# A change to a kernel

A Trainium2 kernel in Tile for eight cores. Each change is traced through the code before it is run; then its result is given, and at the end why.

## The inputs

From the reference program:

~~~python
D_MODEL = 1024
BATCH = 1
SEQ = 512
DEPTH = 2
HEAD_DIM = 64
N_HEADS = D_MODEL // HEAD_DIM
A_KV_HEADS = 4
CMP_BLOCK = 32
CMP_STRIDE = 16
CMP_HIDDEN = 256
SEL_BLOCK = 64
N_SELECT = 16
WINDOW_A = 512
QUERY_BLOCK = 128
B_KV_HEADS = 2
WINDOW_B = 128
N_A_LAYERS = max(1, DEPTH // 2)
D_FF = 2816
CONV_WIDTH = 3
ROPE_THETA = 10000.0
EPS = 1e-6
NEG = -1e30
FORCE = 1e6
A_SPLIT = [N_HEADS * HEAD_DIM] + [A_KV_HEADS * HEAD_DIM] * 6 + [3 * N_HEADS]
A_IN_COLS = sum(A_SPLIT)
kernel_name = 'hybrid_nsa_swa_sink_yoco_convffn'
_drawn_inputs = setup_float32
def setup_float32(seed: int = 0) -> dict:
    key = jax.random.key(0)
    ks = jax.random.split(key, 18)
    d = D_MODEL
    n_a = N_A_LAYERS
    n_b = DEPTH - N_A_LAYERS
    f32 = jnp.float32
    def w(k, shape, fan_in):
        return jax.random.normal(k, shape, f32) * (fan_in ** -0.5)
    def gain(k, shape):
        return 1.0 + 0.02 * jax.random.normal(k, shape, f32)
    return {
        'x': jax.random.normal(ks[0], (BATCH, SEQ, d), f32),
        'norm_attn': gain(ks[1], (DEPTH, d)),
        'norm_ffn': gain(ks[2], (DEPTH, d)),
        'a_w_in': w(ks[3], (n_a, d, A_IN_COLS), d),
        'a_cmp_pos': 0.1 * jax.random.normal(ks[4], (n_a, 2, CMP_BLOCK, HEAD_DIM), f32),
        'a_cmp_w1': w(ks[5], (n_a, 2, CMP_BLOCK * HEAD_DIM, CMP_HIDDEN), CMP_BLOCK * HEAD_DIM),
        'a_cmp_w2': w(ks[6], (n_a, 2, CMP_HIDDEN, HEAD_DIM), CMP_HIDDEN),
        'a_w_out': w(ks[7], (n_a, d, d), d),
        'kv_norm': gain(ks[8], (d,)),
        'b_w_kv': w(ks[9], (d, 2 * B_KV_HEADS * HEAD_DIM), d),
        'b_w_q': w(ks[10], (n_b, d, d), d),
        'b_sinks': jax.random.normal(ks[11], (n_b, N_HEADS), f32),
        'b_w_out': w(ks[12], (n_b, d, d), d),
        'ffn_w_in': w(ks[13], (DEPTH, d, 2 * D_FF), d),
        'ffn_conv_w': w(ks[14], (DEPTH, CONV_WIDTH, 2 * D_FF), CONV_WIDTH),
        'ffn_conv_b': 0.02 * jax.random.normal(ks[15], (DEPTH, 2 * D_FF), f32),
        'ffn_w_out': w(ks[16], (DEPTH, D_FF, d), D_FF),
        'final_norm': gain(ks[17], (d,)),
    }
def setup_float32(seed=0):
    import zlib
    import numpy as np
    out = dict(_drawn_inputs(seed))
    spreads = {}
    factors = {'norm_attn': 7.632,
     'norm_ffn': 2.674,
     'kv_norm': 8.0,
     'b_sinks': 31.344,
     'ffn_conv_b': 2.68,
     'final_norm': 8.248}
    for name, (base, spread) in spreads.items():
        noise = np.random.default_rng([zlib.crc32(name.encode()), seed]).standard_normal(out[name].shape)
        drawn = base * np.exp(spread * noise) if base else spread * noise
        out[name] = jnp.asarray(drawn.astype(out[name].dtype))
    for name, factor in factors.items():
        out[name] = (out[name] * factor).astype(out[name].dtype)
    return out
def setup_inputs():
    return {k: jnp.asarray(v).astype(jnp.bfloat16) for k, v in setup_float32(0).items()}
~~~

## The kernel

This version passes the check below.

~~~python
from contextlib import ExitStack
import numpy as np
import ml_dtypes
import concourse.bass as bass
from concourse import mybir
dt = mybir.dt
ALU = mybir.AluOpType
AF = mybir.ActivationFunctionType
AX = mybir.AxisListType
BF, F16, F32 = dt.bfloat16, dt.float16, dt.float32
P = 128
T = 4
NCH = 2
CT = T // NCH
TK = CT * 16
CW = CT * 128
G8 = [list(range(8))]
NEG = -1e30
EPS = 1e-6
RS = 64.0 / 9.0
MT = [(0, 128), (128, 128), (256, 96)]
def input_shard_spec():
    return {}
def _tables():
    half = 32
    inv = np.float32(10000.0) ** (-np.arange(half, dtype=np.float32) / np.float32(half))
    ang = np.arange(512, dtype=np.float32)[:, None] * inv[None, :]
    cos = np.cos(ang).astype(np.float32).reshape(4, 128, 32).transpose(1, 0, 2)
    sin = np.sin(ang).astype(np.float32).reshape(4, 128, 32).transpose(1, 0, 2)
    sins = np.concatenate([-sin, sin], axis=2)
    cang = (np.arange(32, dtype=np.float32) * 16 + 31)[:, None] * inv[None, :]
    ccos = np.zeros((128, 32), np.float32)
    csin = np.zeros((128, 64), np.float32)
    ccos[:32] = 0.5 * np.cos(cang)
    csin[:32, :32] = -0.5 * np.sin(cang)
    csin[:32, 32:] = 0.5 * np.sin(cang)
    row = (np.arange(128) >= 31).astype(np.float32)[:, None]
    ident = np.eye(128, dtype=np.float32)
    c32 = np.concatenate(
        [cos.reshape(128, 128), sins.reshape(128, 256), ccos, csin, row, ident], axis=1
    )
    q = np.arange(128)[:, None]
    k = np.arange(128)[None, :]
    prev = np.where(k > q, 0.0, NEG)
    cur = np.where(k <= q, 0.0, NEG)
    cm = np.zeros((128, 4, 32))
    for t in range(4):
        e = np.arange(32)[None, :] * 16 + 31
        cm[:, t, :] = np.where(e <= t * 128 + q, 0.0, NEG)
    bfm = np.concatenate([ident, prev, cur, cm.reshape(128, 128)], axis=1).astype(ml_dtypes.bfloat16)
    sel = (np.arange(128)[:, None] % 16 == np.arange(16)[None, :]).astype(np.float16)
    f16m = np.concatenate([ident.astype(np.float16), sel], axis=1)
    c16 = np.concatenate([bfm, f16m.view(ml_dtypes.bfloat16)], axis=1)
    return np.ascontiguousarray(c32), np.ascontiguousarray(c16)
def kernel(tc, ins, outs):
    nc = tc.nc
    V, S, PE, PO, SY = nc.vector, nc.scalar, nc.tensor, nc.gpsimd, nc.sync
    dbg = ins.get("_dbg", {})
    pid = SY.partition_id()
    grp = pid // 2
    grpB = pid // 4
    c32, c16 = _tables()
    c32d = nc.inline_tensor(c32, name="c32")
    c16d = nc.inline_tensor(c16, name="c16")
    with tc.sbuf_pool(name="w", bufs=1) as wp, tc.sbuf_pool(name="a", bufs=1) as ap_, \
            tc.sbuf_pool(name="r", bufs=3) as rp, \
            tc.psum_pool(name="mm", bufs=3) as pmm, tc.psum_pool(name="ps", bufs=3) as pss, \
            tc.psum_pool(name="po", bufs=1) as poo, ExitStack() as es_:
        early = ExitStack()
        ep = early.enter_context(tc.sbuf_pool(name="e", bufs=1))
        def etile(shape, d, name):
            return ep.tile(shape, d, name=name)
        def wt(shape, d, name):
            return wp.tile(shape, d, name=name)
        def mm(shape, d=F32, name="mm"):
            return pmm.tile(shape, d, name="mmt", tag="mm")
        def ds(a, n):
            return bass.ds(a, n)
        xs = [etile([P, 1024], BF, f"x{t}") for t in range(T)]
        x2 = ins["x"][0]
        wA = etile([P, 8, 518], BF, "wA")
        wv3 = ins["a_w_in"][0].rearrange("(k p) c -> p k c", p=P)
        k16 = wt([P, c16.shape[1]], BF, "k16")
        gn = wt([48, P], BF, "gn")
        def ld_wa(i):
            base = [1536, 2048, 1024, 1280, 1792, 2304][i]
            SY.dma_start(out=wA[:, :, 128 + 64 * i:192 + 64 * i], in_=wv3[:, :, ds(grp * 64 + base, 64)])
        wmt = wt([P, 512], BF, "wmt")
        V.memset(wmt[:], 0.0)
        pob = [poo.tile([P, 512], F32, name=f"pob{i}") for i in range(2)]
        def warm(n, rhs=None):
            for i in range(n):
                r_ = wmt[:, 0:128] if rhs is None else rhs
                PE.matmul(pob[0][:, 384:384 + r_.shape[-1]], wmt[:, 0:128], r_, start=True, stop=True)
        S.dma_start(out=gn[0:16, :], in_=ins["norm_attn"][:, :].rearrange("l (k p) -> (l k) p", p=P))
        S.dma_start(out=k16[:], in_=c16d[:, :])
        S.dma_start(out=xs[0][:], in_=x2[0:P, :])
        SY.dma_start(out=wA[:, :, 0:128], in_=wv3[:, :, ds(pid * 128, 128)])
        ld_wa(0)
        ld_wa(1)
        for t in (1, 2, 3):
            SY.dma_start(out=xs[t][:], in_=x2[t * P:(t + 1) * P, :])
        k32 = wt([P, c32.shape[1]], F32, "k32")
        SY.dma_start(out=k32[:], in_=c32d[:, :])
        for i in range(2, 6):
            ld_wa(i)
        SY.dma_start(out=wA[:, :, 512:518], in_=wv3[:, :, ds(pid * 6 + 2560, 6)])
        SY.dma_start(out=gn[16:32, :], in_=ins["norm_ffn"][:, :].rearrange("l (k p) -> (l k) p", p=P))
        SY.dma_start(out=gn[32:40, :], in_=ins["kv_norm"][:].rearrange("(k p) -> k p", p=P))
        SY.dma_start(out=gn[40:48, :], in_=ins["final_norm"][:].rearrange("(k p) -> k p", p=P))
        w1 = etile([P, 32, 256], BF, "w1")
        for a in range(2):
            SY.dma_start(out=w1[64 * a:64 * a + 64, :, :],
                         in_=ins["a_cmp_w1"][0, a].rearrange("(i d) h -> d i h", d=64))
        posn = wt([32, 2, 64], BF, "posn")
        SY.dma_start(out=posn[:], in_=ins["a_cmp_pos"][0].rearrange("a i d -> i a d"))
        w2 = wt([P, 2, 2, 64], BF, "w2")
        for a in range(2):
            SY.dma_start(out=w2[:, a, :, :], in_=ins["a_cmp_w2"][0, a].rearrange("(h p) d -> p h d", p=P))
        xo = [wt([TK, 1024], BF, f"xo{c}") for c in range(NCH)]
        for t in range(T):
            SY.dma_start(out=xo[t // CT][16 * (t % CT):16 * (t % CT) + 16, :], in_=x2[ds(pid * 16 + t * P, 16), :])
        wo = [wt([P, 8, 1024], BF, "wo0"), None]
        SY.dma_start(out=wo[0][:], in_=ins["a_w_out"][0].rearrange("(k p) c -> p k c", p=P))
        fin = [wt([P, 8, 704], BF, "fin0"), None]
        fout = [wt([P, 3, 1024], BF, "fout0"), None]
        cvn = wt([8, 704], BF, "cvn")
        def load_ffn(l):
            v = ins["ffn_w_in"][l].rearrange("(k p) c -> p k c", p=P)
            for s in range(2):
                SY.dma_start(out=fin[l][:, :, 352 * s:352 * s + 352], in_=v[:, :, ds(pid * 352 + 2816 * s, 352)])
            o = ins["ffn_w_out"][l]
            SY.dma_start(out=fout[l][:, 0:2, :], in_=o[ds(pid * 352, 256), :].rearrange("(k p) c -> p k c", p=P))
            SY.dma_start(out=fout[l][0:96, 2, :], in_=o[ds(pid * 352 + 256, 96), :])
        for l in range(2):
            for s in range(2):
                SY.dma_start(out=cvn[4 * l:4 * l + 3, 352 * s:352 * s + 352],
                             in_=ins["ffn_conv_w"][l][:, ds(pid * 352 + 2816 * s, 352)])
                SY.dma_start(out=cvn[4 * l + 3:4 * l + 4, 352 * s:352 * s + 352],
                             in_=ins["ffn_conv_b"][l:l + 1, ds(pid * 352 + 2816 * s, 352)])
        load_ffn(0)
        wB = wt([P, 8, 256], BF, "wB")
        SY.dma_start(out=wB[:, :, 0:128], in_=ins["b_w_q"][0].rearrange("(k p) c -> p k c", p=P)[:, :, ds(pid * 128, 128)])
        bkv = ins["b_w_kv"][:, :].rearrange("(k p) c -> p k c", p=P)
        for s in range(2):
            SY.dma_start(out=wB[:, :, 128 + 64 * s:192 + 64 * s], in_=bkv[:, :, ds(grpB * 64 + 128 * s, 64)])
        snk = wt([P, 2], BF, "snk")
        SY.dma_start(out=snk[:], in_=ins["b_sinks"][0, ds(pid * 2, 2)].partition_broadcast(P))
        identb = k16[:, 0:128]
        mprev = k16[:, 128:256]
        mcur = k16[:, 256:384]
        mband = k16[:, 128:384]
        def cmask(t):
            return k16[:, 384 + 32 * t:384 + 32 * t + 31]
        ident16 = k16[:, 512:640].bitcast(F16)
        sel = k16[:, 640:656].bitcast(F16)
        cos = k32[:, 0:128].rearrange("p (t d) -> p t d", t=4)
        sins = k32[:, 128:384].rearrange("p (t d) -> p t d", t=4)
        ccos = k32[:, 384:416]
        csin = k32[:, 416:480]
        rowv = k32[:, 480:481]
        identf = k32[:, 481:609]
        ones = wt([P, P], BF, "ones")
        V.memset(ones[:], 1.0 / 1024.0)
        gT = wt([P, 48], F32, "gT")
        def begin():
            pw = mm([P, 512])
            for i in range(8):
                PE.matmul(pw[:], wmt[:, 0:128], wmt[:], start=True, stop=True)
            pg = mm([P, 48], BF)
            PE.transpose(pg[:, 0:16], gn[0:16, :], identb[0:16, 0:16])
            S.copy(gT[:, 0:16], pg[:, 0:16])
            for k in range(8):
                S.mul(whi[:, k, :], wA[:, k, 0:256], gT[:, k:k + 1])
        cv = wt([P, 6, 8], F32, "cv")
        def gains():
            pg = mm([P, 48], BF)
            PE.transpose(pg[:], gn[:], identb[0:48, 0:48])
            S.copy(gT[:, 16:48], pg[:, 16:48])
        def conv_params():
            pc = mm([P, 6, 8], BF)
            for s in range(2):
                for m, (o, n) in enumerate(MT):
                    PE.transpose(pc[0:n, 3 * s + m, :], cvn[0:8, 352 * s + o:352 * s + o + n], identb[0:8, 0:8])
            S.copy(cv[:, 0:2, :], pc[:, 0:2, :])
            S.copy(cv[0:96, 2, :], pc[0:96, 2, :])
            S.mul(cv[:, 3:5, :], pc[:, 3:5, :], 0.5)
            S.mul(cv[0:96, 5, :], pc[0:96, 5, :], 0.5)
        def g_ap(i, w):
            return gT[:, 8 * i:8 * i + 8].unsqueeze(2).to_broadcast([P, 8, w])
        def rsqrt(out, x, n, more=False):
            y = rp.tile([P, n], F32, name="rsy", tag=f"rsy{n}", bufs=2)
            a = rp.tile([P, n], F32, name="rsa", tag=f"rsa{n}", bufs=2)
            V.tensor_scalar(out=y[:].bitcast(dt.int32), in0=x.bitcast(dt.int32), scalar1=-0.5, scalar2=1597463007.0,
                            op0=ALU.mult, op1=ALU.add)
            V.tensor_tensor(out=a[:], in0=y[:], in1=y[:], op=ALU.mult)
            V.tensor_tensor(out=a[:], in0=a[:], in1=x, op=ALU.mult)
            V.scalar_tensor_tensor(out=a[:], in0=a[:], scalar=-10.0 / 3.0, in1=a[:], op0=ALU.add, op1=ALU.mult)
            V.scalar_tensor_tensor(out=y[:] if more else out, in0=a[:], scalar=5.0, in1=y[:], op0=ALU.add, op1=ALU.mult)
            if more:
                V.tensor_tensor(out=a[:], in0=y[:], in1=y[:], op=ALU.mult)
                V.scalar_tensor_tensor(out=a[:], in0=a[:], scalar=-0.5 / RS, in1=x, op0=ALU.mult, op1=ALU.mult)
                V.scalar_tensor_tensor(out=out, in0=a[:], scalar=1.5, in1=y[:], op0=ALU.add, op1=ALU.mult)
        xT = [etile([P, 8, P], BF, f"xT{t}") for t in range(T)]
        ssq = wt([P, T], F32, "ssq")
        rstd = wt([P, T], F32, "rstd")
        hrstd = wt([P, T], F32, "hrstd")
        msq = wt([P, T], F32, "msq")
        whi = etile([P, 8, 256], F16, "whi")
        wlo = etile([P, 8, 256], F16, "wlo")
        wvv = etile([P, 8, 262], F16, "wvv")
        def x_t(t):
            pt = mm([P, 8, P], BF)
            for k in range(8):
                PE.transpose(pt[:, k, :], xs[t][:, k * P:(k + 1) * P], identb)
            V.tensor_copy(xT[t][:], pt[:])
        def gram(t):
            pgm = mm([P, P])
            for k in range(8):
                PE.matmul(pgm[:], xT[t][:, k, :], xT[t][:, k, :], start=k == 0, stop=k == 7)
            jk = rp.tile([P, P], F16, name="jk", tag="jk", bufs=1)
            V.scalar_tensor_tensor(out=jk[:], in0=pgm[:], scalar=1.0 / 1024.0, in1=identb, op0=ALU.mult, op1=ALU.mult,
                                   accum_out=ssq[:, t:t + 1])
        def rst(t):
            sl = slice(t, t + 2)
            V.tensor_scalar(out=msq[:, sl], in0=ssq[:, sl], scalar1=EPS, scalar2=RS, op0=ALU.add, op1=ALU.mult)
            rsqrt(rstd[:, sl], msq[:, sl], 2, more=True)
            V.tensor_scalar(out=hrstd[:, sl], in0=rstd[:, sl], scalar1=0.5, scalar2=None, op0=ALU.mult)
        def mk_wlo():
            for k in range(8):
                V.scalar_tensor_tensor(out=wlo[:, k, :], in0=wA[:, k, 0:256], scalar=gT[:, k:k + 1], in1=whi[:, k, :],
                                       op0=ALU.mult, op1=ALU.subtract)
        def scale_v():
            for k in range(8):
                S.mul(wvv[:, k, :], wA[:, k, 256:518], gT[:, k:k + 1])
        cosr = etile([P, T, 32], F32, "cosr")
        sinr = etile([P, T, 64], F32, "sinr")
        qA = [wt([P, 2, P], F16, f"qA{t}") for t in range(T)]
        kT = wt([P, 4, 512], F16, "kT")
        vsb = [wt([P, 256], F16, f"vsb{t}") for t in range(T)]
        gates = [wt([P, 6], F32, f"gates{t}") for t in range(T)]
        kv = wt([P, 544], F16, "kv")
        pas = [None] * T
        def proj_qk(ts, ks=range(8)):
            for t in ts:
                if ks[0] == 0:
                    pas[t] = pss.tile([P, 4, 2, 32], F32, name="pas", tag="s") if t < 3 else mm([P, 4, 2, 32])
            for k in ks:
                for w in (whi, wlo):
                    for t in ts:
                        PE.matmul(pas[t][:], xT[t][:, k, :], w[:, k, :], start=k == 0 and w is whi, stop=k == 7 and w is wlo)
        QK = {}
        def rope_a(t):
            PO.tensor_scalar(out=cosr[:, t, :], in0=cos[:, t, :], scalar1=rstd[:, t:t + 1], scalar2=None, op0=ALU.mult)
            PO.tensor_scalar(out=sinr[:, t, :], in0=sins[:, t, :], scalar1=rstd[:, t:t + 1], scalar2=None, op0=ALU.mult)
            pa = pas[t]
            t1 = rp.tile([P, 4, 2, 32], F32, name="t1", tag="t1", bufs=2)
            t2 = rp.tile([P, 4, 2, 32], F32, name="t2", tag="t2", bufs=2)
            cb = cosr[:, t, :].unsqueeze(1).unsqueeze(1).to_broadcast([P, 4, 2, 32])
            V.tensor_tensor(out=t1[:], in0=pa[:], in1=cb, op=ALU.mult)
            for hf in range(2):
                V.tensor_tensor(out=t2[:, :, hf, :], in0=pa[:, :, 1 - hf, :],
                                in1=sinr[:, t, 32 * hf:32 * hf + 32].unsqueeze(1).to_broadcast([P, 4, 32]), op=ALU.mult)
            sm = ep.tile([P, 4, 64], F32, name="sm", tag="sm", bufs=2)
            V.tensor_tensor(out=sm[:], in0=t1[:].rearrange("p h s d -> p h (s d)"),
                            in1=t2[:].rearrange("p h s d -> p h (s d)"), op=ALU.add)
            qk = ep.tile([P, 12, 64], F16, name="qk", tag="qk", bufs=2)
            ksb = sm[:, 2:4, :].unsqueeze(2).to_broadcast([P, 2, 2, 64])
            khi = qk[:, 4:8, :].rearrange("p (b u) d -> p b u d", u=2)
            klo = qk[:, 8:12, :].rearrange("p (b u) d -> p b u d", u=2)
            S.copy(qk[:, 0:4:2, :], sm[:, 0:2, :])
            S.copy(khi, ksb)
            PO.tensor_tensor(out=qk[:, 1:4:2, :], in0=sm[:, 0:2, :], in1=qk[:, 0:4:2, :], op=ALU.subtract)
            for u in range(2):
                PO.tensor_tensor(out=klo[:, :, u, :], in0=sm[:, 2:4, :], in1=khi[:, :, u, :], op=ALU.subtract)
            QK[t] = qk
        def rope_t(t):
            qk = QK[t]
            pq = mm([P, 6, P], F16)
            for i in range(6):
                PE.transpose(pq[:, i, :], qk[:, 2 * i:2 * i + 2, :].rearrange("p a d -> p (a d)"), ident16)
            S.mul(qA[t][:], pq[:, 0:2, :], 0.125)
            V.tensor_copy(kT[:, :, t * P:(t + 1) * P], pq[:, 2:6, :])
        def proj_v(t):
            pv = mm([P, 262])
            for k in range(8):
                PE.matmul(pv[:], xT[t][:, k, :], wvv[:, k, :], start=k == 0, stop=k == 7)
            V.tensor_scalar(out=vsb[t][:, 0:128], in0=pv[:, 0:128], scalar1=rstd[:, t:t + 1], scalar2=None, op0=ALU.mult)
            S.mul(vsb[t][:, 128:256], pv[:, 128:256], rstd[:, t:t + 1])
            th = rp.tile([P, 6], F32, name="gth", tag="gth")
            S.activation(th[:], pv[:, 256:262], AF.Tanh, scale=hrstd[:, t:t + 1])
            V.tensor_scalar(out=gates[t][:], in0=th[:], scalar1=0.5, scalar2=0.5, op0=ALU.mult, op1=ALU.add)
            if t == 0:
                V.tensor_scalar(out=gates[t][:, 0:6:3], in0=gates[t][:, 0:6:3], scalar1=rowv, scalar2=None, op0=ALU.mult)
        def pk_t(t):
            pk = mm([P, P], F16)
            PE.transpose(pk[:], vsb[t][:, 0:128], ident16)
            V.tensor_copy(kv[:, t * P:(t + 1) * P], pk[:])
        hb = wt([P, 4], F32, "hb")
        z = wt([P, 4, 31], F32, "z")
        zz = wt([P, 4, 31], F32, "zz")
        hid = wt([P, 4, 31], F16, "hid")
        vcc = wt([31, 64], F16, "vcc")
        c1 = wt([31, 2, 32], F32, "c1")
        c2 = wt([31, 2, 32], F32, "c2")
        kcd = wt([31, 64], F32, "kcd")
        kcx = wt([31, 4, 64], F16, "kcx")
        kccT = wt([P, 2, 31], F16, "kccT")
        def compress():
            ppos = mm([P, 32], BF)
            PE.transpose(ppos[:], posn[:].rearrange("i a d -> i (a d)"), identb[0:32, 0:32])
            V.tensor_copy(kv[:, 512:544], ppos[:])
            phids = [mm([P, 2, 33]) for _ in range(2)]
            for hf in range(2):
                for i in range(32):
                    for a in range(2):
                        o = 64 * a
                        PE.matmul(phids[a][:, hf, :], w1[o:o + 64, i, hf * P:hf * P + P],
                                  kv[o:o + 64, i:i + 16 * 32 + 1:16], start=i == 0, stop=i == 31)
            CM["phids"] = phids
        CM = {}
        def compress_a():
            phids = CM["phids"]
            for a in range(2):
                V.tensor_copy(hb[:, 2 * a:2 * a + 2], phids[a][:, :, 32])
                V.tensor_tensor(out=z[:, 2 * a:2 * a + 2, :], in0=phids[a][:, :, 0:31],
                                in1=hb[:, 2 * a:2 * a + 2].unsqueeze(2).to_broadcast([P, 2, 31]), op=ALU.add)
            V.tensor_tensor(out=zz[:], in0=z[:], in1=z[:], op=ALU.mult)
            V.tensor_scalar(out=zz[:], in0=zz[:], scalar1=0.044715, scalar2=1.0, op0=ALU.mult, op1=ALU.add)
            V.tensor_tensor(out=zz[:], in0=zz[:], in1=z[:], op=ALU.mult)
            S.activation(zz[:], zz[:], AF.Tanh, scale=0.7978845608028654)
            V.scalar_tensor_tensor(out=hid[:], in0=zz[:], scalar=1.0, in1=z[:], op0=ALU.add, op1=ALU.mult)
        def compress_b():
            pkc = mm([P, 2, 2, 32])
            for a in range(2):
                for hf in range(2):
                    PE.matmul(pkc[0:31, a, :, :], hid[:, 2 * a + hf, :], w2[:, a, hf, :], start=hf == 0, stop=hf == 1)
            S.mul(vcc[:], pkc[0:31, 1, :, :].rearrange("p s d -> p (s d)"), 0.5)
            V.tensor_tensor(out=c1[:], in0=pkc[0:31, 0, :, :], in1=ccos[0:31, :].unsqueeze(1).to_broadcast([31, 2, 32]), op=ALU.mult)
            for hf in range(2):
                V.tensor_tensor(out=c2[:, hf, :], in0=pkc[0:31, 0, 1 - hf, :], in1=csin[0:31, 32 * hf:32 * hf + 32], op=ALU.mult)
            V.tensor_tensor(out=kcd[:], in0=c1[:].rearrange("p s d -> p (s d)"), in1=c2[:].rearrange("p s d -> p (s d)"), op=ALU.add)
            kcb = kcd[:].unsqueeze(1).to_broadcast([31, 2, 64])
            V.tensor_copy(kcx[:, 0:2, :], kcb)
            V.tensor_tensor(out=kcx[:, 2:4, :], in0=kcb, in1=kcx[:, 0:2, :], op=ALU.subtract)
        def compress_c():
            pkt = mm([P, 2, 32], F16)
            for i in range(2):
                PE.transpose(pkt[:, i, 0:31], kcx[:, 2 * i:2 * i + 2, :].rearrange("p a d -> p (a d)"), ident16[0:31, 0:31])
            V.tensor_copy(kccT[:], pkt[:, :, 0:31])
        gB = wt([P, 8, 256], F16, "gB")
        snf = wt([P, 2], F32, "snf")
        nsnk = wt([P, 2], F32, "nsnk")
        def scale_b():
            for k in range(8):
                PO.tensor_scalar(out=gB[:, k, 0:128], in0=wB[:, k, 0:128], scalar1=gT[:, 8 + k:9 + k], scalar2=None, op0=ALU.mult)
                PO.tensor_scalar(out=gB[:, k, 128:256], in0=wB[:, k, 128:256], scalar1=gT[:, 32 + k:33 + k], scalar2=None, op0=ALU.mult)
            PO.tensor_copy(snf[:], snk[:])
            PO.tensor_scalar(out=nsnk[:], in0=snk[:], scalar1=-1.0, scalar2=None, op0=ALU.mult)
        flip = [0]
        def evac(out, in_):
            flip[0] ^= 1
            if flip[0]:
                V.tensor_copy(out, in_)
            else:
                S.copy(out, in_)
        def pv_unit(po, units, vs):
            n = len(units)
            kn = units[0][2]
            pe_ = mm([P, 512], F16)
            for i, (E, o, kn) in enumerate(units):
                PE.transpose(pe_[0:kn, i * P:i * P + P], E[:, o:o + kn], ident16)
            es = rp.tile([P, 512], F16, name="es", tag="es", bufs=3)
            evac(es[0:kn, 0:n * P], pe_[0:kn, 0:n * P])
            for i, (dst, v, st, sp) in enumerate(vs):
                PE.matmul(dst, es[0:kn, i * P:i * P + P], v, start=st, stop=sp)
        osb = [[wt([P, 8, CT, 16], F16, f"osb{l}{c}") for c in range(NCH)] for l in range(2)]
        A = {}
        def sc(t, g):
            nk = (t + 1) * P
            if t not in A:
                den = rp.tile([P, 2, 3], F32, name="den", tag="den", bufs=4)
                nm = rp.tile([P, 2, 3], F32, name="nm", tag="nm", bufs=4)
                po = pob[t % 2][:, 0:384].rearrange("p (h b d) -> p h b d", h=2, b=3)
                A[t] = (den, nm, po, {}, {})
            den, nm, po, Es, _ = A[t]
            per = max(1, 512 // nk)
            us = [(h, br) for br in (1, 2) for h in range(2)][g * per:(g + 1) * per]
            ps = pss.tile([P, 512], F32, name="psS", tag="s")
            for i, (h, br) in enumerate(us):
                pp = ps[:, i * nk:(i + 1) * nk]
                PE.matmul(pp, qA[t][:, h, :], kT[:, br - 1, 0:nk], start=True, stop=False)
                PE.matmul(pp, qA[t][:, h, :], kT[:, br + 1, 0:nk], start=False, stop=False)
                PE.matmul(ps[:, (i + 1) * nk - P:(i + 1) * nk], identb, mcur, start=False, stop=True)
            nmu = rp.tile([P, 4], F32, name="nmu", tag="nmu", bufs=6)
            V.tensor_reduce(out=nmu[:, 0:len(us)], in_=ps[:, 0:len(us) * nk].rearrange("p (u k) -> p u k", k=nk),
                            axis=AX.X, op=ALU.max, negate=True)
            for i, (h, br) in enumerate(us):
                E = rp.tile([P, 512], F16, name="E", tag="E", bufs=8)
                S.activation(E[:, 0:nk], ps[:, i * nk:(i + 1) * nk], AF.Exp, bias=nmu[:, i:i + 1], accum_out=den[:, h, br:br + 1])
                Es[h, br] = E
        def et(t, u):
            den, nm, po, Es, es_ = A[t]
            h, br = u % 2, 1 + u // 2
            pe_ = mm([P, 512], F16)
            for b in range(t + 1):
                PE.transpose(pe_[:, b * P:b * P + P], Es[h, br][:, b * P:b * P + P], ident16)
            es = rp.tile([P, 512], F16, name="es", tag="es", bufs=3)
            evac(es[:, 0:(t + 1) * P], pe_[:, 0:(t + 1) * P])
            es_[u] = es
        def pv(t, u):
            den, nm, po, Es, es_ = A[t]
            h, br = u % 2, 1 + u // 2
            for b in range(t + 1):
                PE.matmul(po[:, h, br, :], es_[u][:, b * P:b * P + P], vsb[b][:, 64 * (br + 1):64 * (br + 2)], start=b == 0, stop=b == t)
        def cs(t):
            den, nm, po, Es, es_ = A[t]
            ps = pss.tile([P, 2, 31], F32, name="psC", tag="s")
            for h in range(2):
                PE.matmul(ps[:, h, :], qA[t][:, h, :], kccT[:, 0, :], start=True, stop=False)
                PE.matmul(ps[:, h, :], qA[t][:, h, :], kccT[:, 1, :], start=False, stop=False)
                PE.matmul(ps[:, h, :], identb, cmask(t), start=False, stop=True)
            V.tensor_reduce(out=nm[:, 0:2, 0], in_=ps[:], axis=AX.X, op=ALU.max, negate=True)
            E = rp.tile([P, 2, 32], F16, name="Ec", tag="Ec", bufs=4)
            for h in range(2):
                S.activation(E[:, h, 0:31], ps[:, h, :], AF.Exp, bias=nm[:, h, 0:1], accum_out=den[:, h, 0:1])
            Es["c"] = E
        def ce(t):
            den, nm, po, Es, es_ = A[t]
            pe_ = mm([P, 512], F16)
            for h in range(2):
                PE.transpose(pe_[0:31, h * P:h * P + P], Es["c"][:, h, 0:31], ident16)
            es = rp.tile([31, 256], F16, name="esc", tag="esc", bufs=2)
            evac(es[:], pe_[0:31, 0:256])
            es_["c"] = es
            r = rp.tile([P, 2, 3], F32, name="r", tag="r")
            V.reciprocal(r[:], den[:])
            V.tensor_tensor(out=r[:], in0=r[:], in1=gates[t][:].rearrange("p (h b) -> p h b", b=3), op=ALU.mult)
            es_["r"] = r
        def cp(t):
            den, nm, po, Es, es_ = A[t]
            for h in range(2):
                PE.matmul(po[:, h, 0, :], es_["c"][:, h * P:h * P + P], vcc[:, :], start=True, stop=True)
            o3 = rp.tile([P, 2, 3, 64], F32, name="o3", tag="o3", bufs=1)
            V.tensor_tensor(out=o3[:], in0=po, in1=es_["r"][:].unsqueeze(3).to_broadcast([P, 2, 3, 64]), op=ALU.mult)
            oa = rp.tile([P, 2, 64], F32, name="oa", tag="oa", bufs=2)
            V.tensor_tensor(out=oa[:], in0=o3[:, :, 0, :], in1=o3[:, :, 1, :], op=ALU.add)
            on = rp.tile([P, 2, 64], F16, name="on", tag="on", bufs=2)
            V.tensor_tensor(out=on[:], in0=oa[:], in1=o3[:, :, 2, :], op=ALU.add)
            es_["on"] = on
        def ot(t):
            o_t(0, t, A[t][4]["on"])
        def o_t(l, t, on):
            pt = mm([P, 8, 16], F16)
            PE.transpose(pt[:].rearrange("p s j -> p (s j)"), on[:].rearrange("p h d -> p (h d)"), ident16)
            S.copy(osb[l][t // CT][:, :, t % CT, :], pt[:])
        def exchange(dst, src, **kw):
            with tc.collective(replica_groups=G8, shared_outs=[dst], sems=1) as cc:
                inc = cc.remote_dma_broadcast_einops(dst, src, remote_sem=cc.sems[0], **kw)
                cc.wait_inc(cc.sems[0], inc, acquire=[dst])
        orv = [[wt([P, 8, TK], F16, f"orv{l}{c}") for c in range(NCH)] for l in range(2)]
        hsb = [wt([P, 8, TK], F32, f"hsb{c}") for c in range(NCH)]
        evy = [wt([P, 8, 8, CT, 16], F16, f"evy{c}") for c in range(NCH)]
        prv = [wt([P, CT, 1024], F16, f"prv{c}") for c in range(NCH)]
        def ex_o(l, c):
            exchange(orv[l][c][:], osb[l][c][:].rearrange("p s t j -> p s (t j)"), rearrange="R p S f -> S p R f")
        def ex_h(c, hn):
            exchange(evy[c][:].rearrange("p r k t j -> p r (k t j)"), hn[:].rearrange("p k f -> p (k f)"), repeat="R p f -> S p R f")
        NM = {}
        def norm_a(c, gi):
            hsrc = hsb[c][:]
            sq = rp.tile([P, 8, TK], BF, name="sq", tag="sq", bufs=2)
            S.activation(sq[:], hsrc, AF.Square)
            hg = hsrc
            if gi is not None:
                hgt = rp.tile([P, 8, TK], F32, name="hg", tag="hg", bufs=2)
                V.tensor_tensor(out=hgt[:], in0=hsrc, in1=g_ap(gi, TK), op=ALU.mult)
                hg = hgt[:]
            NM[c] = (sq, hg)
        def norm_b(c, odt):
            sq, hg = NM[c]
            pz = mm([P, TK])
            for k in range(8):
                PE.matmul(pz[:], ones[:], sq[:, k, :], start=k == 0, stop=k == 7)
            rs = rp.tile([P, TK], F32, name="rs", tag="rs", bufs=2)
            ms = rp.tile([P, TK], F32, name="ms", tag="ms", bufs=2)
            V.tensor_scalar(out=ms[:], in0=pz[:], scalar1=EPS, scalar2=RS, op0=ALU.add, op1=ALU.mult)
            rsqrt(rs[:], ms[:], TK)
            hn = rp.tile([P, 8, TK], odt, name="hn", tag="hn" if odt == F16 else "ho", bufs=2)
            V.tensor_tensor(out=hn[:], in0=hg, in1=rs[:].unsqueeze(1).to_broadcast([P, 8, TK]), op=ALU.mult)
            return hn
        def nb(c):
            ex_h(c, norm_b(c, F16))
        def op(l, c):
            ph = mm([P, 8, TK])
            for d in range(8):
                for r_ in range(8):
                    PE.matmul(ph[:, d, :], wo[l][:, r_, d * P:(d + 1) * P], orv[l][c][:, r_, :],
                              start=r_ == 0, stop=l == 1 and r_ == 7)
                if l == 0:
                    PE.matmul(ph[:, d, :], xo[c][:, d * P:(d + 1) * P], identb[0:TK, 0:TK], start=False, stop=True)
            if l == 0:
                S.copy(hsb[c][:], ph[:])
            else:
                V.tensor_tensor(out=hsb[c][:], in0=ph[:], in1=hsb[c][:], op=ALU.add)
            norm_a(c, 2 + l)
        u16 = [wt([P, 514], F16, f"u{m}") for m in range(6)]
        for m in range(6):
            PO.memset(u16[m][:, 0:2], 0.0)
        ACTS = {}
        def ffn_in(l, c, ms=(0, 1, 2)):
            acts = ACTS.setdefault((l, c), [])
            for m in ms:
                o, n = MT[m]
                cc = []
                for s in range(2):
                    mi = 3 * s + m
                    pu = mm([P, CT, 8, 16])
                    for k in range(8):
                        PE.matmul(pu[0:n], fin[l][:, k, 352 * s + o:352 * s + o + n],
                                  evy[c][:, :, k, :, :].rearrange("p r t j -> p t r j"), start=k == 0, stop=k == 7)
                    pf = pu[0:n].rearrange("p t r j -> p (t r j)")
                    u = u16[mi]
                    S.copy(u[0:n, 2 + c * CW:2 + (c + 1) * CW], pf)
                    def cw(i):
                        return cv[0:n, mi, 4 * l + i:4 * l + i + 1]
                    t0 = rp.tile([P, CW], F32, name="t0", tag="t0", bufs=4)
                    S.activation(t0[0:n], pf, AF.Identity, bias=cw(3), scale=cw(2))
                    V.scalar_tensor_tensor(out=t0[0:n], in0=u[0:n, 1 + c * CW:1 + (c + 1) * CW], scalar=cw(1), in1=t0[0:n],
                                           op0=ALU.mult, op1=ALU.add)
                    co = rp.tile([P, CW], F16, name="co", tag="co", bufs=3)
                    V.scalar_tensor_tensor(out=co[0:n], in0=u[0:n, c * CW:(c + 1) * CW], scalar=cw(0), in1=t0[0:n],
                                           op0=ALU.mult, op1=ALU.add)
                    cc.append(co)
                th = rp.tile([P, CW], F16, name="th", tag="th", bufs=2)
                S.activation(th[0:n], cc[0][0:n], AF.Tanh, scale=0.5)
                sg = rp.tile([P, CW], F16, name="sg", tag="sg", bufs=2)
                V.scalar_tensor_tensor(out=sg[0:n], in0=th[0:n], scalar=1.0, in1=cc[0][0:n], op0=ALU.add, op1=ALU.mult)
                act = rp.tile([P, CW], F16, name=f"act{m}", tag=f"act{m}", bufs=2)
                V.tensor_tensor(out=act[0:n], in0=sg[0:n], in1=cc[1][0:n], op=ALU.mult)
                acts.append(act)
        PT = {}
        def fo_(l, c, tts=(0, 1)):
            acts = ACTS[l, c]
            if tts[0] == 0:
                PT[l, c] = rp.tile([P, CT, 1024], F16, name="part", tag="part", bufs=2)
            part = PT[l, c]
            for tt in tts:
                for hf in range(2):
                    pp = pss.tile([P, 512], F32, name="pp", tag="s")
                    for m, (o, n) in enumerate(MT):
                        PE.matmul(pp[:], acts[m][0:n, tt * P:(tt + 1) * P], fout[l][0:n, m, hf * 512:hf * 512 + 512],
                                  start=m == 0, stop=m == 2)
                    evac(part[:, tt, hf * 512:hf * 512 + 512], pp[:])
            if tts[-1] == CT - 1:
                exchange(prv[c][:], part[:], rearrange="R (S j) t d -> S (R j) t d")
        def rd(c, gi=None):
            ph = mm([P, 8, CT, 16])
            for d in range(8):
                for tt in range(CT):
                    PE.matmul(ph[:, d, tt, :], prv[c][:, tt, d * P:(d + 1) * P], sel, start=True, stop=True)
            V.tensor_tensor(out=hsb[c][:], in0=ph[:].rearrange("p k t j -> p k (t j)"), in1=hsb[c][:], op=ALU.add)
            norm_a(c, gi)
        qTB = [wt([P, P], F16, f"qTB{t}") for t in range(T)]
        kTB = wt([P, 512], F16, "kTB")
        vB = [wt([P, 64], F16, f"vB{t}") for t in range(T)]
        QB = {}
        def pj(c):
            for tt in range(CT):
                t = c * CT + tt
                pb = mm([P, 4, 2, 32])
                ht = rp.tile([P, 8, 8, 16], F16, name="ht", tag="ht", bufs=2)
                V.tensor_copy(ht[:], evy[c][:, :, :, tt, :].rearrange("p r k j -> p k r j"))
                for k in range(8):
                    PE.matmul(pb[:], ht[:, k, :, :].rearrange("p r j -> p (r j)"), gB[:, k, :], start=k == 0, stop=k == 7)
                QB[t] = pb
            for tt in range(CT):
                t = c * CT + tt
                pb = QB[t]
                t1 = rp.tile([P, 4, 2, 32], F32, name="t1", tag="t1", bufs=2)
                t2 = rp.tile([P, 4, 2, 32], F32, name="t2", tag="t2", bufs=2)
                V.tensor_tensor(out=t1[:, 0:3], in0=pb[:, 0:3],
                                in1=cos[:, t, :].unsqueeze(1).unsqueeze(1).to_broadcast([P, 3, 2, 32]), op=ALU.mult)
                for hf in range(2):
                    V.tensor_tensor(out=t2[:, 0:3, hf, :], in0=pb[:, 0:3, 1 - hf, :],
                                    in1=sins[:, t, 32 * hf:32 * hf + 32].unsqueeze(1).to_broadcast([P, 3, 32]), op=ALU.mult)
                S.copy(vB[t][:], pb[:, 3, :, :].rearrange("p s d -> p (s d)"))
                qk = rp.tile([P, 4, 64], F16, name="qkB", tag="qkB")
                a1 = t1[:].rearrange("p h s d -> p h (s d)")
                a2 = t2[:].rearrange("p h s d -> p h (s d)")
                V.tensor_tensor(out=qk[:, 0:3, :], in0=a1[:, 0:3, :], in1=a2[:, 0:3, :], op=ALU.add)
                V.tensor_copy(qk[:, 3, :], qk[:, 2, :])
                QB[t] = qk
        def trb(c):
            for tt in range(CT):
                t = c * CT + tt
                qk = QB[t]
                pq = mm([P, 2, P], F16)
                for i in range(2):
                    PE.transpose(pq[:, i, :], qk[:, 2 * i:2 * i + 2, :].rearrange("p a d -> p (a d)"), ident16)
                S.mul(qTB[t][:], pq[:, 0, :], 0.125)
                V.tensor_copy(kTB[:, t * P:(t + 1) * P], pq[:, 1, :])
        AB = {}
        def sb(c):
            den = rp.tile([P, 4], F32, name="denB", tag="denB")
            nm = rp.tile([P, 4], F32, name="nmB", tag="nmB")
            es = rp.tile([P, 4], F32, name="esB", tag="esB")
            Es = []
            for tt in range(CT):
                t = c * CT + tt
                b0 = max(t - 1, 0)
                n = (t + 1 - b0) * P
                u = 2 * tt
                ps = [pss.tile([P, 512], F32, name="psS", tag="s") if (tt, h) != (1, 1) else mm([P, 512]) for h in range(2)]
                for h in range(2):
                    hs = slice(64 * h, 64 * h + 64)
                    PE.matmul(ps[h][:, 0:n], qTB[t][hs, :], kTB[hs, b0 * P:(t + 1) * P], start=True, stop=False)
                for h in range(2):
                    PE.matmul(ps[h][:, 0:n], identb, mband if t else mcur, start=False, stop=True)
                for h in range(2):
                    V.tensor_reduce(out=nm[:, u + h:u + h + 1], in_=ps[h][:, 0:n], axis=AX.X, op=ALU.max, negate=True)
                V.tensor_tensor(out=nm[:, u:u + 2], in0=nm[:, u:u + 2], in1=nsnk[:], op=ALU.min)
                E = rp.tile([P, 512], F16, name="E", tag="E", bufs=8)
                for h in range(2):
                    S.activation(E[:, h * n:h * n + n], ps[h][:, 0:n], AF.Exp, bias=nm[:, u + h:u + h + 1],
                                 accum_out=den[:, u + h:u + h + 1])
                V.tensor_tensor(out=es[:, u:u + 2], in0=snf[:], in1=nm[:, u:u + 2], op=ALU.add)
                Es.append(E)
            S.activation(es[:], es[:], AF.Exp)
            V.tensor_tensor(out=den[:], in0=den[:], in1=es[:], op=ALU.add)
            r = rp.tile([P, 4], F32, name="rB", tag="rB")
            V.reciprocal(r[:], den[:])
            AB[c] = (r, Es)
        def pvb(c, w=0):
            r, Es = AB[c]
            st = []
            for tt in range(CT):
                t = c * CT + tt
                nb_ = 2 if t else 1
                n = 2 * nb_
                pe_ = mm([P, 512], F16)
                for i in range(n):
                    PE.transpose(pe_[:, i * P:i * P + P], Es[tt][:, i * P:i * P + P], ident16)
                es = rp.tile([P, 512], F16, name="es", tag="es", bufs=3)
                if tt == 0:
                    V.tensor_copy(es[:, 0:n * P], pe_[:, 0:n * P])
                else:
                    S.copy(es[:, 0:n * P], pe_[:, 0:n * P])
                st.append((t, nb_, es))
            warm(w)
            ons = []
            for t, nb_, es in st:
                po = pob[t % 2][:, 0:128].rearrange("p (h d) -> p h d", h=2)
                for h in range(2):
                    for i in range(nb_):
                        b = t - nb_ + 1 + i
                        PE.matmul(po[:, h, :], es[:, (h * nb_ + i) * P:(h * nb_ + i + 1) * P], vB[b][:], start=i == 0, stop=i == nb_ - 1)
                on = rp.tile([P, 2, 64], F16, name="on", tag="on", bufs=2)
                V.tensor_tensor(out=on[:], in0=po, in1=r[:, 2 * (t % CT):2 * (t % CT) + 2].unsqueeze(2).to_broadcast([P, 2, 64]), op=ALU.mult)
                ons.append((t, on))
            warm(w)
            for t, on in ons:
                o_t(1, t, on)
            ex_o(1, c)
        FN = {}
        def fa(c):
            FN[c] = norm_b(c, BF)
        def fb(c):
            ho = FN[c]
            fn = lps["lp"].tile([16, CT, 1024], BF, name="fn", tag="fn", bufs=2)
            for tt in range(CT):
                pf = mm([16, 1024], BF)
                for d in range(8):
                    PE.transpose(pf[:, d * P:(d + 1) * P], ho[:, d, tt * 16:tt * 16 + 16], identb)
                evac(fn[:, tt, :], pf[:])
            exchange(lps["fo"][c][:], fn[:], repeat="R j t d -> S (R j) t d")
            SY.dma_start(out=outs[0][0].rearrange("(t p) d -> p t d", p=P)[:, c * CT:(c + 1) * CT, :], in_=lps["fo"][c][:])
        lps = {}
        def late():
            early.close()
            lp = es_.enter_context(tc.sbuf_pool(name="l", bufs=1, reuse_waits="tile"))
            lps["lp"] = lp
            wo[1] = lp.tile([P, 8, 1024], BF, name="wo1")
            fin[1] = lp.tile([P, 8, 704], BF, name="fin1")
            fout[1] = lp.tile([P, 3, 1024], BF, name="fout1")
            lps["fo"] = [lp.tile([P, CT, 1024], BF, name=f"fo{c}") for c in range(NCH)]
            SY.dma_start(out=wo[1][:], in_=ins["b_w_out"][0].rearrange("(k p) c -> p k c", p=P))
        def late2():
            g = orv[0][0][:, 0, 0:1]
            for d in (fin[1][:, 0, 0:1], fin[1][:, 0, 352:353], fout[1][:, 0, 0:1], fout[1][:, 2, 0:1]):
                V.tensor_copy(d, g)
            load_ffn(1)
        with tc.manual_schedule(engines={mybir.EngineType.PE}):
            begin()
            x_t(0)
            warm(10)
            x_t(1)
            mk_wlo()
            proj_qk((0, 1), range(0, 4))
            x_t(2)
            gram(0)
            gram(1)
            rst(0)
            x_t(3)
            scale_v()
            proj_qk((0, 1), range(4, 8))
            gram(2)
            gram(3)
            rst(2)
            rope_a(0)
            proj_v(0)
            proj_v(1)
            rope_a(1)
            pk_t(0)
            proj_v(2)
            rope_t(0)
            pk_t(1)
            proj_v(3)
            rope_t(1)
            pk_t(2)
            with tc.high_priority():
                pk_t(3)
            sc(0, 0)
            gains()
            compress()
            with tc.high_priority():
                compress_a()
            sc(1, 0)
            proj_qk((2,), range(0, 4))
            et(0, 0)
            et(0, 1)
            sc(1, 1)
            proj_qk((2,), range(4, 8))
            rope_a(2)
            with tc.high_priority():
                compress_b()
            pv(0, 0)
            et(0, 2)
            pv(0, 1)
            et(0, 3)
            proj_qk((3,), range(0, 4))
            pv(0, 2)
            with tc.high_priority():
                compress_c()
            et(1, 0)
            pv(0, 3)
            et(1, 1)
            proj_qk((3,), range(4, 8))
            with tc.high_priority():
                cs(0)
            with tc.high_priority():
                cs(1)
            pv(1, 0)
            et(1, 2)
            pv(1, 1)
            et(1, 3)
            with tc.high_priority():
                ce(0)
            with tc.high_priority():
                ce(1)
            pv(1, 2)
            pv(1, 3)
            rope_t(2)
            with tc.high_priority():
                cp(0)
            with tc.high_priority():
                cp(1)
            rope_a(3)
            sc(2, 0)
            sc(2, 1)
            with tc.high_priority():
                ot(0)
            with tc.high_priority():
                ot(1)
            ex_o(0, 0)
            rope_t(3)
            late()
            sc(2, 2)
            et(2, 0)
            et(2, 1)
            sc(2, 3)
            pv(2, 0)
            et(2, 2)
            late2()
            pv(2, 1)
            sc(3, 0)
            et(2, 3)
            scale_b()
            with tc.high_priority():
                op(0, 0)
            sc(3, 1)
            pv(2, 2)
            cs(2)
            cs(3)
            with tc.high_priority():
                nb(0)
            pv(2, 3)
            et(3, 0)
            sc(3, 2)
            ce(2)
            pv(3, 0)
            et(3, 1)
            cp(2)
            sc(3, 3)
            pv(3, 1)
            et(3, 2)
            ce(3)
            pv(3, 2)
            et(3, 3)
            ot(2)
            pv(3, 3)
            cp(3)
            ot(3)
            ex_o(0, 1)
            conv_params()
            ffn_in(0, 0, (0,))
            op(0, 1)
            nb(1)
            ffn_in(0, 0, (1, 2))
            ffn_in(0, 1, (0,))
            fo_(0, 0)
            ffn_in(0, 1, (1, 2))
            rd(0)
            nb(0)
            fo_(0, 1)
            warm(20)
            pj(0)
            rd(1)
            trb(0)
            warm(6)
            nb(1)
            sb(0)
            warm(16)
            pvb(0, 8)
            warm(8)
            pj(1)
            op(1, 0)
            trb(1)
            nb(0)
            sb(1)
            warm(16)
            pvb(1, 8)
            warm(12)
            ffn_in(1, 0, (0,))
            op(1, 1)
            nb(1)
            ffn_in(1, 0, (1, 2))
            ffn_in(1, 1, (0,))
            fo_(1, 0)
            ffn_in(1, 1, (1, 2))
            rd(0, 5)
            fo_(1, 1, (0,))
            fo_(1, 1, (1,))
            fa(0)
            fb(0)
            rd(1, 5)
            warm(8)
            fa(1)
            warm(16)
            fb(1)
~~~

## The check

Each version is built for the chip and then run in the instruction-level simulator with its race detector on. The run must end, and the outputs must be finite and agree with the reference within bounds. A version can fail by a data race, a semaphore race, a deadlock, NaN or inf, wrong values, a read of memory that it has not written, or a refusal by the build. The simulator fills memory that was never written with NaN and refuses most reads of bytes that still belong to an earlier tile. Tile gives a tile its slot at its first write; tiles of one tag take their slots in the order in which the code first writes them, while other ready work may be reordered; a deadlock over slots is found when the kernel is built.

## Change 1, to the kernel above

~~~diff
--- before.py
+++ after.py
@@ -125,10 +125,10 @@
         fin = [wt([P, 8, 704], BF, "fin0"), None]
         fout = [wt([P, 3, 1024], BF, "fout0"), None]
         cvn = wt([8, 704], BF, "cvn")
-        def load_ffn(l):
+        def load_in(l, s):
             v = ins["ffn_w_in"][l].rearrange("(k p) c -> p k c", p=P)
-            for s in range(2):
-                SY.dma_start(out=fin[l][:, :, 352 * s:352 * s + 352], in_=v[:, :, ds(pid * 352 + 2816 * s, 352)])
+            SY.dma_start(out=fin[l][:, :, 352 * s:352 * s + 352], in_=v[:, :, ds(pid * 352 + 2816 * s, 352)])
+        def load_out(l):
             o = ins["ffn_w_out"][l]
             SY.dma_start(out=fout[l][:, 0:2, :], in_=o[ds(pid * 352, 256), :].rearrange("(k p) c -> p k c", p=P))
             SY.dma_start(out=fout[l][0:96, 2, :], in_=o[ds(pid * 352 + 256, 96), :])
@@ -138,7 +138,9 @@
                              in_=ins["ffn_conv_w"][l][:, ds(pid * 352 + 2816 * s, 352)])
                 SY.dma_start(out=cvn[4 * l + 3:4 * l + 4, 352 * s:352 * s + 352],
                              in_=ins["ffn_conv_b"][l:l + 1, ds(pid * 352 + 2816 * s, 352)])
-        load_ffn(0)
+        load_in(0, 0)
+        load_in(0, 1)
+        load_out(0)
         wB = wt([P, 8, 256], BF, "wB")
         SY.dma_start(out=wB[:, :, 0:128], in_=ins["b_w_q"][0].rearrange("(k p) c -> p k c", p=P)[:, :, ds(pid * 128, 128)])
         bkv = ins["b_w_kv"][:, :].rearrange("(k p) c -> p k c", p=P)
@@ -491,14 +493,19 @@
             return hn
         def nb(c):
             ex_h(c, norm_b(c, F16))
-        def op(l, c):
-            ph = mm([P, 8, TK])
-            for d in range(8):
+        PH = {}
+        def op(l, c, ds_=range(8)):
+            if ds_[0] == 0:
+                PH[l, c] = mm([P, 8, TK])
+            ph = PH[l, c]
+            for d in ds_:
                 for r_ in range(8):
                     PE.matmul(ph[:, d, :], wo[l][:, r_, d * P:(d + 1) * P], orv[l][c][:, r_, :],
                               start=r_ == 0, stop=l == 1 and r_ == 7)
                 if l == 0:
                     PE.matmul(ph[:, d, :], xo[c][:, d * P:(d + 1) * P], identb[0:TK, 0:TK], start=False, stop=True)
+            if ds_[-1] != 7:
+                return
             if l == 0:
                 S.copy(hsb[c][:], ph[:])
             else:
@@ -676,6 +683,7 @@
             exchange(lps["fo"][c][:], fn[:], repeat="R j t d -> S (R j) t d")
             SY.dma_start(out=outs[0][0].rearrange("(t p) d -> p t d", p=P)[:, c * CT:(c + 1) * CT, :], in_=lps["fo"][c][:])
         lps = {}
+        wo1v = ins["b_w_out"][0].rearrange("(k p) c -> p k c", p=P)
         def late():
             early.close()
             lp = es_.enter_context(tc.sbuf_pool(name="l", bufs=1, reuse_waits="tile"))
@@ -684,12 +692,19 @@
             fin[1] = lp.tile([P, 8, 704], BF, name="fin1")
             fout[1] = lp.tile([P, 3, 1024], BF, name="fout1")
             lps["fo"] = [lp.tile([P, CT, 1024], BF, name=f"fo{c}") for c in range(NCH)]
-            SY.dma_start(out=wo[1][:], in_=ins["b_w_out"][0].rearrange("(k p) c -> p k c", p=P))
+            SY.dma_start(out=wo[1][:, 0:4, :], in_=wo1v[:, 0:4, :])
         def late2():
             g = orv[0][0][:, 0, 0:1]
-            for d in (fin[1][:, 0, 0:1], fin[1][:, 0, 352:353], fout[1][:, 0, 0:1], fout[1][:, 2, 0:1]):
+            for d in (wo[1][:, 4, 0:1], fin[1][:, 0, 0:1]):
                 V.tensor_copy(d, g)
-            load_ffn(1)
+            SY.dma_start(out=wo[1][:, 4:8, :], in_=wo1v[:, 4:8, :])
+            load_in(1, 0)
+        def late3():
+            g = evy[0][:, 0, 0, 0, 0:1]
+            for d in (fin[1][:, 0, 352:353], fout[1][:, 0, 0:1], fout[1][:, 2, 0:1]):
+                V.tensor_copy(d, g)
+            load_in(1, 1)
+            load_out(1)
         with tc.manual_schedule(engines={mybir.EngineType.PE}):
             begin()
             x_t(0)
@@ -786,33 +801,39 @@
             sc(3, 0)
             et(2, 3)
             scale_b()
-            with tc.high_priority():
-                op(0, 0)
+            op(0, 0, range(0, 2))
+            cs(2)
+            cs(3)
+            op(0, 0, range(2, 4))
             sc(3, 1)
             pv(2, 2)
-            cs(2)
-            cs(3)
+            op(0, 0, range(4, 6))
+            et(3, 0)
+            pv(2, 3)
+            ce(2)
+            with tc.high_priority():
+                op(0, 0, range(6, 8))
+            sc(3, 2)
             with tc.high_priority():
                 nb(0)
-            pv(2, 3)
-            et(3, 0)
-            sc(3, 2)
-            ce(2)
+            late3()
             pv(3, 0)
             et(3, 1)
             cp(2)
+            ce(3)
             sc(3, 3)
             pv(3, 1)
             et(3, 2)
-            ce(3)
+            conv_params()
             pv(3, 2)
             et(3, 3)
             ot(2)
+            warm(8)
             pv(3, 3)
             cp(3)
+            warm(12)
             ot(3)
             ex_o(0, 1)
-            conv_params()
             ffn_in(0, 0, (0,))
             op(0, 1)
             nb(1)
~~~

### Trace

1. The hunks in order.
 - `load_ffn` splits into `load_in(l, s)` and `load_out(l)`, touching `fin[l]` and `fout[l]` on the SY queue.
 - `load_ffn(0)` becomes three calls with the same transfers.
 - `op` takes `ds_` and keeps its PSUM tile (tag "mm", bufs=3) in `PH[l, c]` between calls.
 - `late` loads only `wo[1][:, 0:4, :]`, through `wo1v`.
 - `late2` touches `wo[1][:, 4, 0:1]` and `fin[1][:, 0, 0:1]`, then loads the other half of wo1 and half of fin1.
 - `late3` is new: it reads one column of `evy[0]`, touches fin1 and fout1, and loads the rest.
 - The schedule cuts op(0,0) into four, and moves cs(2), cs(3), nb(0), et(3,0), ce(2), ce(3) and conv_params. It adds late3, warm(8) and warm(12).

2. Loads for layer 0. `load_in(0, 0)`, `load_in(0, 1)`, `load_out(0)` write columns 0:352 and 352:704 of fin0, fout0 rows 0:128 for k = 0, 1, and rows 0:96 for k = 2. These are the same four DMAs in the same order, so this hunk changes nothing.

3. Does splitting `op` lose a piece? `range(0, 2)[0]` is 0, so the tile is made; it is [P, 8, 32] fp32, 1024 bytes, inside one bank. The calls (0,2), (2,4), (4,6) end at 1, 3, 5 and return early. `range(6, 8)[-1]` is 7, so `S.copy(hsb[c][:], ph[:])` and `norm_a` run once, after all eight columns. Default calls have first 0 and last 7. Each d finishes its group (eight matmuls, then the xo matmul with `stop=True`) before the next `start=True` in that bank. The Trainium skill's page on PSUM says that `first_mm` clears bits, not data, so finished columns stay. Other matmuls between the pieces go to other banks. Closed by `ph = PH[l, c]`.

4. Can the held "mm" slot deadlock? Between op(0,0,0:2) and op(0,0,6:8) the new "mm" tiles are et(3,0) and ce(2); cs, sc and pv use tag "s" or pob. With three slots, one held by PH, two remain for these two. The evacuation of each is a copy by V or S that needs only PE results already issued. pas[3] was released by rope_a(3) earlier. So even without any reuse all three tiles fit. nb(0) then takes a slot after `S.copy` of ph and an evacuation free some. No cycle.

5. Tag "es" (bufs=3). Order: et(2,2), pv(2,1), et(2,3), pv(2,2), et(3,0), pv(2,3), pv(3,0), et(3,1), pv(3,1). At et(3,0) the live ones are es(2,3) and es(3,0), plus possibly es(2,2) until its pv, which is earlier on PE. Three slots are enough. Tag "E" (bufs=8): four tiles for t=2 and four for t=3 are eight in all. Tag "Ec" (bufs=4) has four users. No wait here points forward.

6. Split of wo1. `late` loads k = 0..3, `late2` k = 4..7; together they are all eight. `V.tensor_copy(wo[1][:, 4, 0:1], g)` is overwritten by the later DMA, a tracked WAW. The first reader is op(1,0), far later. fin1 columns 0:352 come from late2, columns 352:704 and fout1 from late3, before ffn_in(1,0). fout1 with k = 2 is read at rows 0:n with n = 96 only, and the DMA fills those.

7. Is late3's source written? `g = evy[0][:, 0, 0, 0, 0:1]` indexes [P, 8, 8, CT, 16] to [P, 1]. nb(0) with ex_h(0) is traced just before late3() and fills evy[0], with `acquire=[dst]`. The copy is fp16 to bf16 in SBUF on V, which is legal. Closed by `cc.wait_inc(cc.sems[0], inc, acquire=[dst])`.

8. cs(2) and cs(3) move ahead of sc(3,1). cs(3) needs `A[3]`, made by sc(3,0), which is traced earlier, and kccT from compress_c. It writes `nm[:, 0:2, 0]` and `den[:, h, 0:1]` for both h. Fine.

9. ce(2) moves ahead of sc(3,2). It runs `V.reciprocal(r[:], den[:])` over den of t=2, all six values per row. For t=2, nk = 384 and per = max(1, 512 // 384) = 1, so sc(2,0..3) write (h,br) = (0,1), (1,1), (0,2), (1,2); cs(2) writes br = 0 for both. All five calls precede ce(2). Complete.

10. ce(3) by the same count. For t=3, nk = 512 and per = 1, so each sc(3,g) handles exactly one unit of `[(h, br) for br in (1, 2) for h in range(2)]`: g=0 is (0,1), g=1 is (1,1), g=2 is (0,2), g=3 is (1,2). The new order reads:
 sc(3,0), cs(2), cs(3), sc(3,1), ..., sc(3,2), nb(0), late3, pv(3,0), et(3,1), cp(2), **ce(3), sc(3,3)**.
 The removed line stood after et(3,2), hence after sc(3,3). Now ce(3) comes before it. Written in den of t=3 when ce(3) is traced: [h0,0], [h1,0], [h0,1], [h1,1], [h0,2]. Missing: `den[:, 1, 2]`, whose only writer is `S.activation(E[:, 0:nk], ..., accum_out=den[:, h, br:br + 1])` in sc(3,3). `V.reciprocal(r[:], den[:])` reads all [P, 2, 3], so one fp32 per partition has no writer before the read.

11. Could dependency tracking save it? Tile records the read first and the write second, so the pair is a WAR: sc(3,3)'s activation waits for the reciprocal. That holds the wrong order fast rather than mending it. `manual_schedule` covers only PE, but reordering on V and S cannot cross a tracked dependency on the same bytes. The fault is therefore met on every schedule.

12. What lies in those bytes? den has tag "den" with bufs=4 and the tiles are t = 0..3. If the t=3 tile has a fresh slot, the bytes were never written and hold the NaN fill. If it has the slot released by t=0 or t=1 after ce(0) or ce(1), the bytes belong to an earlier tile, and the simulator refuses that read. Either way the first thing wrong is a read of something the tile never wrote. Followed on, NaN would pass through `es_["r"]`, cp(3)'s o3 and on, osb, and the exchange to all cores.

13. Remaining places. conv_params moves earlier; cvn and identb were loaded at the start and cv is first read in ffn_in(0,0). warm(8) and warm(12) write `pob[0][:, 384:512]`; t=3 uses pob[1], and cp(2) read pob[0] earlier, with a tracked order. The `start=True` there clears the bits of a bank whose groups are finished. et(3,3) follows sc(3,3), so that order holds.

14. Weighing. The split op, the held PSUM slot, the late loads and the warm matmuls close. Step 10 is certain on every schedule: ce(3) takes the reciprocal of `den[:, 1, 2]` before sc(3,3) produces it. The forecast is a read of unwritten or another tile's memory; NaN in the results is the nearest alternative, as its consequence.

Verdict before the run: it reads memory that it has not written, or goes out of bounds (chance of passing: 3 in 100).

### Result

The version read memory that it had not written, or went out of bounds.

~~~text
concourse.bass_interp.WorkerFailure: Worker process crashed during simulation: 1 (exit code 1), 2 (exit code 1), 3 (exit code 1), 4 (exit code 1), 5 (exit code 1), 6 (exit code 1), 7 (exit code 1), 8 (exit code 1)
Worker 1 raised RuntimeError: Attempt to read data for sbuf tensor den_1051 (id: 179) accessed memory that's partially uninitialized
(The other workers' errors are in this exception's `raised`, and on stderr.)
~~~

## Trying a fix

Step 10 found this fault. The partially uninitialized sbuf tensor den_1051 is the t=3 den tile; ce(3) reads its six columns while `den[:, 1, 2]` still awaits sc(3,3). Moving ce(3) just behind sc(3,3) supplies the missing write before the reciprocal and keeps it ahead of et(3,2).

~~~diff
--- before.py
+++ after.py
@@ -821,6 +821,6 @@
             et(3, 1)
             cp(2)
+            sc(3, 3)
             ce(3)
-            sc(3, 3)
             pv(3, 1)
             et(3, 2)
~~~

All four sc(3,g) calls and cs(3) now precede ce(3), so its reciprocal reads six written columns; ce(2) already has its five producers. The swap adds no tile: ce(3) takes one of three mm slots after PH is evacuated, and es["r"] is ready before cp(3). The remaining risk is a fault that the early stop hid, in the split op, the late loads or late3's read of evy[0]; their dependencies are tracked, so passing is likely. Chance of passing: 88 in 100.

The patched version passed the check.

The pass confirms that `ce(3)` before `sc(3, 3)` was the only fault the check found; the patched version was not run on a chip. The swap cures the fault. It gives up only the place of `ce(3)` ahead of `sc(3, 3)`. Moving just the reciprocal and gate product into `cp` would keep the early transposes, which do not read `den`. The other hunks were not tested one by one.

## Why change 1 failed

A read of a whole tile needs every piece written earlier in code order, because Tile takes its dependencies from the order of the accesses; a later write only waits for the read. Before the change, `ce(3)` stood after `et(3, 2)`, and so after all four `sc(3, g)` calls.

A chip would be harmed too (not run): by the code, the reciprocal would use whatever those SBUF bytes held, and `cp(3)` multiplies by the result.

The trace in hindsight. The forecast was right, and step 10 decided it. Step 12 left two cases open, bytes never written or bytes of an earlier tile. The message points to the first: tag "den" has `bufs=4` and only four tiles, so t=3 need not reuse a slot, and "partially uninitialized" fits one missing value of six. The path of NaN through `cp(3)` and the exchange in step 12 was not run. The patched version changes only the order of `ce(3)` and `sc(3, 3)` and passes, so the check finds no fault in the split `op`, the late loads and the added `warm` calls, which steps 3 to 7 and 13 had closed.

To carry over. When a schedule edit moves a step that reads a tile filled piece by piece, or one that writes a piece of it, list the call that writes each piece that is read, with the per-call count worked out for that trip, and check that all of them still come before the read.
